# A change to a kernel

A Trainium2 kernel in Tile. Each change is traced through the code before it is run; then its result is given, and at the end why.

## The inputs

From the reference program:

~~~python
D_MODEL = 2048
BATCH = 1
SEQ = 256
DEPTH = 1
DEC_BATCH = 8
DEC_SEQ = 4
PAST_LEN = 2048
PAGE_SIZE = 128
HEAD_DIM = 128
HEADS_PER_GROUP = 4
GROUPS = ((128, 1), (512, 4), (2048, 16))
N_GROUPS = 3
N_ATT_HEADS = N_GROUPS * HEADS_PER_GROUP
ATT_WIDTH = N_ATT_HEADS * HEAD_DIM
ATT_OUT = HEADS_PER_GROUP * HEAD_DIM
BAND = 128
ATT_SCALE = HEAD_DIM ** -0.5
Q_BLOCK = 128
D_CONV = D_MODEL
CONV_W = 3
D_FF = 5632
LN_EPS = 1e-5
ALPHA = (2.0 * DEPTH) ** 0.25
BETA = (8.0 * DEPTH) ** -0.25
kernel_name = 'hybrid_shortconv_dilated_swa_convffn_step'
_drawn_inputs = setup_inputs
def setup_inputs(seed: int = 0) -> dict:
    key = jax.random.key(seed)
    ks = jax.random.split(key, 24)
    f32 = jnp.float32
    def nrm(k, shape, scale):
        return jax.random.normal(k, shape, f32) * scale
    col_scale = jnp.concatenate([jnp.full((sz,), sc, f32) for sz, sc in
                                 zip(_proj_sizes(), (BETA, 1.0, 1.0, 1.0, 1.0, BETA, 1.0, 1.0))])
    w_in = nrm(ks[0], (D_MODEL, sum(_proj_sizes())), D_MODEL ** -0.5) * col_scale
    kv_shape = lambda win: (DEC_BATCH, min(win, PAST_LEN), 2, HEADS_PER_GROUP, HEAD_DIM)
    return {
        'x_prompt': nrm(ks[1], (BATCH, SEQ, D_MODEL), 1.0),
        'x_sample': nrm(ks[2], (DEC_BATCH, DEC_SEQ, D_MODEL), 1.0),
        'state_conv_mix': nrm(ks[3], (DEC_BATCH, CONV_W - 1, D_CONV), 1.0),
        'cache_kv0': nrm(ks[4], kv_shape(GROUPS[0][0]), 1.0),
        'cache_kv1': nrm(ks[5], kv_shape(GROUPS[1][0]), 1.0),
        'cache_kv2': nrm(ks[6], kv_shape(GROUPS[2][0]), 1.0),
        'state_conv_ffn': nrm(ks[7], (DEC_BATCH, CONV_W - 1, D_FF), 1.0),
        'w_in': w_in,
        'w_conv_mix': nrm(ks[8], (CONV_W, D_CONV), CONV_W ** -0.5),
        'w_branch_a': nrm(ks[9], (D_CONV, D_MODEL), BETA * D_CONV ** -0.5),
        'w_branch_b': nrm(ks[10], (ATT_OUT, D_MODEL), BETA * ATT_OUT ** -0.5),
        'w_out': nrm(ks[11], (D_MODEL, D_MODEL), BETA * D_MODEL ** -0.5),
        'ln1_g': 1.0 + nrm(ks[12], (D_MODEL,), 0.02),
        'ln1_b': nrm(ks[13], (D_MODEL,), 0.02),
        'w_up': nrm(ks[14], (D_MODEL, 2 * D_FF), BETA * D_MODEL ** -0.5),
        'w_conv_ffn': nrm(ks[15], (CONV_W, D_FF), CONV_W ** -0.5),
        'w_down': nrm(ks[16], (D_FF, D_MODEL), BETA * D_FF ** -0.5),
        'ln2_g': 1.0 + nrm(ks[17], (D_MODEL,), 0.02),
        'ln2_b': nrm(ks[18], (D_MODEL,), 0.02),
    }
def setup_inputs(seed=0):
    import zlib
    import numpy as np
    out = dict(_drawn_inputs(seed))
    spreads = {}
    factors = {'ln1_g': 7.991, 'ln1_b': 7.592, 'ln2_g': 8.015, 'ln2_b': 8.047}
    for name, (base, spread) in spreads.items():
        noise = np.random.default_rng([zlib.crc32(name.encode()), seed]).standard_normal(out[name].shape)
        drawn = base * np.exp(spread * noise) if base else spread * noise
        out[name] = __import__('jax').numpy.asarray(drawn.astype(out[name].dtype))
    for name, factor in factors.items():
        out[name] = (out[name] * factor).astype(out[name].dtype)
    return out
~~~

## The kernel

This version passes the check below. Parts that the changes do not touch are left out, as marked.

~~~python
import math
from contextlib import ExitStack
import numpy as np
import concourse.bass as bass
import concourse.tile as tile
from concourse import mybir
from concourse._compat import with_exitstack
F32 = mybir.dt.float32
F32R = mybir.dt.float32r
AF = mybir.ActivationFunctionType
ALU = mybir.AluOpType
AX = mybir.AxisListType
PSUM = bass.MemoryType.PSUM
P = 128
D = 2048
KD = D // P
SEQ = 256
NB, NT = 8, 4
NS = NB * NT
T = SEQ + NS
H = T // 2
HG = H + 1
HX = 2 * HG + 2
FF = 5632
KF = FF // P
HK = KD // 2
THIRDS = (16, 16, 12)
NG, NH = 3, 4
DIL = (1, 4, 16)
BAND = 128
SCALE = P**-0.5
EPS = 1e-5
ALPHA = 2.0**0.25
UW = SEQ + 2 + NB * (NT + 2)
YW = UW - 2
BIG = 1e30
SW = NG * P + NG * NS
NC = 4
NI = SEQ // NC
NW = P // NC
NQ = P // 32
MB = 1 + 2 + 2
SLOPE = [[float(np.float32(2.0 ** (-8.0 * (g * NH + j + 1) / (NG * NH)))) for j in range(NH)] for g in range(NG)]
C_ID = 0
C_SB = C_ID + P
C_BM = C_SB + SW
C_TM = C_BM + NB * NS
C_M0 = C_TM + NT
C_M1 = C_M0 + NG * P
C_W = C_M1 + NG * 2 * P
R_WCM = 0
R_WCF = R_WCM + KD * 3
R_LN = R_WCF + KF * 3
R_SM = R_LN + 4 * KD
R_SF = R_SM + KD * 2 * NB
R_W = R_SF + KF * 2 * NB
NB_QKV = 3 * NG * NH
N_CT = 18
N_REST = 48
N_PIECE = 2
N_WARM = 16
PACE = 12, 13
LATER = 3
N_MOVES = 7
N_MOVES_TWO = 9
N_LATE = 3
SUM_R = 0, 1, 2, 3
SUM_ALL = 15, 4, 5, 6, 7, 12, 13, 14
AHEAD = 5
PLAIN = range(8, 12)
OUT_ORDER = (0, 1), (1, 1), (2, 1), (3, 1), (15, 1), (8, 2), (4, 2), (6, 2), (10, 2), (12, 2), (14, 1)
N_FILL = 3, 8
MEAN_HI, MEAN_LO, DEV_HI, DEV_LO = range(0, P, 32)
@with_exitstack
def layer_kernel(ctx: ExitStack, tc: tile.TileContext, ins, outs):
    nc = tc.nc
    pe, dve, act, pool, sp = nc.tensor, nc.vector, nc.scalar, nc.gpsimd, nc.sync
    big = ctx.enter_context(tc.tile_pool(name="big", bufs=1))
    wp = ctx.enter_context(tc.tile_pool(name="wp", bufs=3))
    wk = ctx.enter_context(tc.tile_pool(name="wk", bufs=2))
    ps = ctx.enter_context(tc.tile_pool(name="ps", bufs=5, space=PSUM))
    uid = [0]
    def nm(s):
        uid[0] += 1
        return f"{s}_{uid[0]}"
    def sb(pl, shape, tag, dt=F32, bufs=None):
        return pl.tile(shape, dt, tag=tag, name=nm(tag), bufs=bufs)
    def acc(half=H):
        return sb(ps, [P, half, 2], "acc")
    def h2(ap):
        return ap.rearrange("p (h a) -> p h a", h=2)
    def h3(ap):
        return ap.rearrange("p k (h a) -> p k h a", h=2)
    def t2(ap):
        return ap.rearrange("p (a h) -> p h a", h=2)
    def att(cols=512):
        return sb(ps, [P, cols], "att", bufs=2)
    def f32(ap):
        return ap.bitcast(F32)
    loads = [0]
    w_load = [None]
    steps_on = [False]
    no_sync = mybir.DependencyInfo(mybir.DependencyClass.NoSync, mybir.DependencyReason.DATA)
    def behind(i, after):
        tc.add_manual_dep(i.ins, after.ins.name, no_sync, reason="pace")
    copies = [(outs["o_rest"][n], ins["rest"][n]) for n in range(N_REST)]
    copies += [(outs["o_" + c][n], ins[c][n]) for n in range(N_CT) for c in ("ck", "cv")]
    def copy_rest(after):
        if copies:
            behind(sp.dma_start(*copies.pop()), after)
    w_split = []
    def half_block(st, k0, n):
        hi = sb(wp, [P, HK, P], "whi", F32R, bufs=4)
        lo = sb(wp, [P, HK, P], "wlo", F32R, bufs=4)
        w_split[:] = split(hi[:, :n, :], lo[:, :n, :], st[:, k0 : k0 + n, :])
        return hi, lo, n
    def weight_list():
# ... lines 118 to 134 left out
    def prepare():
        src, nk = next(w_left, (None, 0))
        if nk == 0:
            return
        st = sb(wp, [P, KD, P], "wst")
        src = src.rearrange("p (k c) -> p k c", c=P)
        loads[0] += 1
        for k0 in range(0, nk, HK if loads[0] == 1 else nk):
            k = slice(k0, k0 + (HK if loads[0] == 1 else nk))
            d = sp.dma_start(st[:, k, :], src[:, k])
        n = loads[0]
        w_load[0] = d
        if n >= 20 and n % 10 in (0, 3, 7):
            copy_rest(d)
        w_ready.append([half_block(st, k0, min(HK, nk - k0)) for k0 in range(0, nk, HK)])
    last_mm = [None]
    prompt = [None, 0]
    soon, some_time = [], []
    all_heads = [False]
    n_moves = [N_MOVES]
    def some_moves(n):
        for _ in range(n):
            for todo in (soon, some_time):
                if todo:
                    todo.pop(0)()
                    break
    def prompt_step():
        some_moves(N_LATE if all_heads[0] else n_moves[0])
        if prompt[0]:
            prompt[1] -= 1
            if prompt[1] <= 0:
                prompt[1] = next(prompt[0], None)
                if prompt[1] is None:
                    prompt[0] = None
    def product(x):
        w = w_ready.pop(0)
        if not w_ready:
            prepare()
        if steps_on[0]:
            next(steps, None)
        o = acc(x[0].shape[-1])
        mms(o, w, x)
        prompt_step()
        return o.rearrange("p a h -> p h a")
    def mms(out, w, x):
        nk = sum(n for _, _, n in w)
        k = 0
        for hi, lo, n in w:
            for c in range(n):
                xh_k, xl_k = (t[:, k].rearrange("p h a -> p a h") for t in x)
                pe.matmul(out, hi[:, c, :], xh_k, start=k == 0, stop=False)
                pe.matmul(out, hi[:, c, :], xl_k, start=False, stop=False)
                last_mm[0] = pe.matmul(out, lo[:, c, :], xh_k, start=False, stop=k == nk - 1)
                k += 1
    def split(hi, lo, src):
        return act.copy(hi, src), dve.tensor_tensor(lo, src, f32(hi), ALU.subtract)
    ones_d = sb(big, [P, P], "ones_d", F32R)
    ones_p = sb(big, [P, P], "ones_p", F32R)
    pool.memset(f32(ones_d), 1.0 / D)
    pool.memset(f32(ones_p), 1.0 / P)
    zero = nc.const_aps.tensor(0.0, [P, 1], F32)
    zeros = [zero.bitcast(F32R).broadcast_to([P, n]) for n in (P, T)]
    o = sb(ps, [P, T], "acc")
    for _ in range(N_WARM):
        pe.matmul(o, *zeros, start=True, stop=True)
    xh = sb(big, [P, KD, HX], "xh", F32R)[:, :, : 2 * HG].rearrange("p k (h a) -> p k h a", h=2)
    xl = sb(big, [P, KD, HX], "xl", F32R)[:, :, : 2 * HG].rearrange("p k (h a) -> p k h a", h=2)
    x_in = ins["x"].rearrange("p (k t) -> p k t", t=T)
    xs = sb(big, [P, KD, T], "yah")
    w_ready = []
    w_two = sb(big, [P, 2, KD, P], "dd")
    w_two_hi = sb(big, [P, 2, KD, P], "yal", F32R)
    w_two_lo = [sb(wk, [P, 2, HK, P], "cache", F32R, bufs=3) for _ in range(2)]
    w_in_two = ins["w_in"][0:2].rearrange("b p (k c) -> p b k c", c=P)
# ... lines 209 to 211 left out
    for k0 in range(0, KD, N_PIECE):
        k = slice(k0, k0 + N_PIECE)
        if k0 == N_PIECE:
            i_table = act.copy(sb(wk, [P, 2], "wgb", bufs=2), zero.broadcast_to([P, 2]))
        i_x = (sp if k0 else act).dma_start(xs[:, k], x_in[:, k])
        for b in ((0, 2),) if k0 else ((0, 1), (1, 2)):
            b = slice(*b)
            sp.dma_start(w_two[:, b, k], w_in_two[:, b, k])
        sp.dma_start(w_one[:, k], w_in_one[:, k])
    casts, rests = [], []
    for k0 in range(0, KD, N_PIECE):
        k = slice(k0, k0 + N_PIECE)
        h = slice(k0 % HK, k0 % HK + N_PIECE)
        parts = (
            (xh[:, k, :, :H], xl[:, k, :, :H], xs[:, k].rearrange("p k (a h) -> p k h a", h=2)),
# ... lines 227 to 229 left out
        if k0:
            casts += [act.copy(hi, src) for hi, lo, src in parts]
            rests += [dve.tensor_tensor(lo, src, f32(hi), ALU.subtract) for hi, lo, src in parts]
            continue
        by_k, by_block = ([tuple(t[:, e : e + 1] for t in parts[n]) for e in range(2)] for n in range(2))
        casts += [act.copy(hi, src) for hi, lo, src in by_k + [parts[2]]]
        rests += [dve.tensor_copy(hi, src) for hi, lo, src in by_block]
        rests += [
            dve.tensor_tensor(lo, src, f32(hi), ALU.subtract) for hi, lo, src in by_k + by_block + [parts[2]]
        ]
    for row in (casts, rests):
        for before, i in zip(row, row[1:]):
            behind(i, before)
    x = (xh[:, :, :, :H], xl[:, :, :, :H])
    x_gb = (xh[:, :, :, :HG], xl[:, :, :, :HG])
    def first_three():
        prepare()
        o = [acc() for _ in range(3)]
        def first_w(lo, b, k):
            if b < 2:
                return w_two_lo[k // HK][:, b, k % HK] if lo else w_two_hi[:, b, k]
            return (w_one_lo if lo else w_one_hi)[k // HK][:, k % HK]
        before = None
        for k0 in range(0, KD, N_PIECE):
            for term in range(3):
                for blocks in ((0, 1), (2,)) if k0 else ((0,), (1,), (2,)):
                    for k in range(k0, k0 + N_PIECE):
                        xk = x[term == 1][:, k].rearrange("p h a -> p a h")
                        for b in blocks:
                            i = pe.matmul(
                                o[b], first_w(term == 2, b, k), xk,
                                start=k == 0 and term == 0, stop=k == KD - 1 and term == 2,
                            )
                            if before is not None:
                                behind(i, before)
                            before = i
        return [t.rearrange("p a h -> p h a") for t in o]
    cst = sb(big, [P, C_BM], "cst")
    sel = sb(big, [P, 32], "sel")
    pa = sb(big, [P, KD * T], "yal")
    pa_at = [0]
    def pa_take(n):
        pa_at[0] += n
        return pa[:, pa_at[0] - n : pa_at[0]]
# ... lines 274 to 286 left out
    def in_q(at, n):
        return xs_flat[:, at : at + n * P].rearrange("p (b k) -> p b k", k=P)
    n = NG * SEQ
    p_two = sT, in_q(0, MB)
    homes_two = (o_two, m_all[0], oT), (in_q(n, 2), in_q(n + SEQ, 2), xs_flat[:, n + 2 * SEQ : n + 3 * SEQ])
    prm = sb(big, [P, R_W], "prm")
    ident = cst[:, C_ID : C_ID + P]
    ybh = sb(big, [P, NH, T], "ybh", F32R)
    ybl = sb(big, [P, NH, T], "ybl", F32R)
    qk_s = sb(big, [P, KF, 2 + 2 * NB], "qk_s").rearrange("p k r -> p (k r)")
    q_s, k_s = (
        qk_s[:, c * NG * NH * NS : (c + 1) * NG * NH * NS].rearrange("p (g j r) -> p g j r", g=NG, j=NH)
        for c in range(2)
    )
    v_s = sb(big, [P, NH, NG, NS], "v_s")
    def load_distances():
        for h, c0 in ((0, C_M0), (1, C_M1)):
            nk = (1 + h) * P
            m = ins["cst"][:, c0 : c0 + NG * nk].rearrange("(i c) (g k) -> c i g k", c=NC, g=NG)
            for c in range(NC):
                at = slice(c * NW, (c + 1) * NW)
                behind(sp.dma_start(m_near[h][at], m[c, :, 0]), w_load[0])
                behind(sp.dma_start(m_all[h][at], m[c, :, 1:]), w_load[0])
        for h in range(2):
            for c in range(NC):
                at = slice(c * NW, (c + 1) * NW)
                pool.tensor_copy(
                    m_far[at, h, :, : (1 + h) * NW], m_all[h][at].rearrange("p g (i c) -> p c g i", c=NC)[:, c]
                )
    def in_a_row(row):
        for before, i in zip(row, row[1:]):
            behind(i, before)
    def turned(out, src, n_in=P, n_out=P):
        for b in range(0, n_in, 32):
            for a in range(0, n_out, 32):
                behind(dve.transpose(out[b : b + 32, :, a : a + 32], src[a : a + 32, :, b : b + 32]), w_split[1])
            yield
    def to_features(j, o_two, o_squares, oT):
        squares(o_squares, o_two)
        for c in range(NC):
            to = oT.rearrange("p (a h i c) -> p a c h i", a=2, h=2, c=NC // 2)[:, c % 2, c // 2]
            for d in range(0, P, 32):
                move(some_time, (c * 32, d), to[d : d + 32], o_squares[c * 32 : (c + 1) * 32, :, d : d + 32], True)
        some_time.append(lambda: split(h2(ybh[:, j])[:, :, :P], h2(ybl[:, j])[:, :, :P], h2(oT)))
    o_next = []
    def far_keys(h, g):
        at = (1 + h) * P + (g - 1) * NI
        return slice(at, at + (1 + h) * NW)
    def output_row():
        row = []
        for j, v, p, sums, homes in o_next:
            po = sb(ps, [P, SEQ], "acc")
# ... lines 339 to 350 left out
        return row
    def squares(out, src):
        behind(dve.transpose(out, src), w_split[1])
    def move(todo, quadrants, out, src, on_dve=False):
        if len(set(quadrants)) == 1:
            pool.tensor_copy(out, src)
        elif on_dve:
            todo.append(lambda: behind(dve.tensor_copy(out, src), w_split[1]))
        else:
            todo.append(lambda: behind(act.copy(out, src), w_split[0]))
    def moved(out, src, on_dve=False):
        for a in range(0, P, 32):
            for b in range(0, P, 32):
                move(soon, (a, b), out[b : b + 32, :, a : a + 32], src[a : a + 32, :, b : b + 32], on_dve)
# ... lines 365 to 367 left out
        row = [last_mm[0]]
        for n, (j, kT, k_class) in enumerate(heads):
            s3[n] += [near_two[:, n * 2 * P : (n + 1) * 2 * P], sb(ps, [P, 3 * P], *(("att", F32, 2), ("long", F32, 1))[n])]
# ... lines 371 to 388 left out
    def no_keys():
        pool.memset(s_half[0][:, P:].rearrange("p (g k) -> p g k", g=NG - 1)[:, :, NW:], -BIG)
# ... lines 391 to 401 left out
        sums = []
# ... lines 403 to 410 left out
    def values(vT):
        squares(v_squares[:, :2], vT[:, 0, :SEQ].rearrange("p (b k) -> p b k", b=2))
        for g in range(1, NG):
            squares(
                v_squares[:, 2:, (g - 1) * NI : g * NI].rearrange("p c (h i) -> p c h i", i=32),
                vT[:, g, :SEQ].rearrange("p (h i c) -> p c h i", h=2, c=NC),
            )
    def first_head(vT):
        values(vT)
        moved(v_two[0], v_squares)
        yield 1
# ... lines 422 to 424 left out
        sums = [softmax(0, s3[0])]
# ... lines 426 to 443 left out
        sums = softmax(j, s3[0])
# ... lines 445 to 464 left out
    def far_tile(tile, w, sums, b):
        n = NH // 2
        rows = slice(b * NT, (b + 1) * NT)
        for h in range(2):
            j = slice(h * n, (h + 1) * n)
            t = tile[:, h * n_half : (h + 1) * n_half]
            yield t, t, w[:, j, rows], sums[:, j, :, rows].rearrange("p j q t -> p j t q")
    def near_tile(tile, w, sums, t, b0):
        n = NB // 4
        for h in range(2):
            b = slice(b0 + h * n, b0 + (h + 1) * n)
            yield (
                halves[h], tile[:, h * n_half : (h + 1) * n_half],
                w.rearrange("p j (b t) -> p t b j", t=NT)[:, t, b],
                sums.rearrange("p j q (b t) -> p t b j q", t=NT)[:, t, b],
            )
    def weighted(part, on_act):
        out, t, w, _ = part
        n = w.shape[1], w.shape[2], P
        o, t = (a.rearrange("p (a b c) -> p a b c", a=n[0], b=n[1]) for a in (out, t))
        if on_act:
            for a in range(n[0]):
                for b in range(n[1]):
                    behind(act.activation(o[:, a, b], t[:, a, b], AF.Copy, scale=w[:, a, b : b + 1]), w_split[0])
            return
        behind(pool.tensor_tensor(o, t, w.unsqueeze(3).broadcast_to([P, *n]), ALU.mult), w_split[1])
    def folded(part):
        t, _, _, out = part
        behind(dve.tensor_reduce(
            out, t.rearrange("p (a b q c) -> p a b q c", a=out.shape[1], b=out.shape[2], c=32), AX.X, ALU.add,
            apply_transpose=True,
        ), w_split[1])
    def sample_steps():
# ... lines 498 to 503 left out
        sums_k, sums_v = (
            [sw[i][:, at * n : (at + 1) * n].rearrange("p (j q r) -> p j q r", j=NH, q=NQ) for i, at in where]
            for where in (((1, 0), (0, 0), (0, 1)), ((0, 1), (1, 0), (1, 1)))
        )
        by_key = sw[1][:, n : n + NG * P]
        def by_row(t):
            return t.rearrange("p (j r) -> p j r", j=NH)
        def four_parts(out, sums, **flags):
            return [
                pe.matmul(by_row(out[q * 32 : (q + 1) * 32]), sel, sums[:, :, q], **flags) for q in range(NQ)
            ]
        ps_s = []
        def key_sums():
            pk = att(NG * P)
            row = []
            for g in range(NG):
                row += four_parts(pk[:, g * P : (g + 1) * P], sums_k[g], start=True, stop=True)
            some_moves(len(soon + some_time))
            all_heads[0] = True
            row = output_row() + row
            ps_s.append(att(NG * NS))
            row += [
                pe.matmul(
                    ps_s[0][j * NS : (j + 1) * NS, k * NS : (k + 1) * NS], q_s[:, k, j, :],
                    k_s[:, k, j, :], start=True, stop=True,
                )
                for k in range(NG) for j in range(NH)
            ]
            in_a_row([last_mm[0]] + row)
            act.copy(by_key, pk)
        def by_fours(blocks):
            todo = blocks()
            return lambda: next(todo, None)
        def scores_by_row():
            yield from turned(*(t[:, : NG * P].rearrange("p (g k) -> p g k", g=NG) for t in (s, by_key)))
        def scores():
            dve.tensor_tensor(s[:, : NG * P], s[:, : NG * P], sbias[:, : NG * P], ALU.add)
            dve.tensor_tensor(s[:, NG * P :], ps_s[0], sbias[:, NG * P :], ALU.add)
            st = sb(wk, [P, 4], "st", bufs=4)
            dve.reduce_max(st[:, 0:1], s, AX.X)
            dve.tensor_scalar_mul(st[:, 1:2], st[:, 0:1], -SCALE)
            act.activation(s, s, AF.Exp, bias=st[:, 1:2], scale=SCALE, accum_out=st[:, 2:3])
            dve.reciprocal(st[:, 3:4], st[:, 2:3])
            dve.tensor_scalar_mul(s, s, st[:, 3:4])
        def weights_by_key():
            blocks = sw[1][:, : (NG + 1) * P].rearrange("p (g k) -> p g k", k=P)
            for b in range(0, P, 32):
                n = NG + (b < NG * NS)
                yield from turned(s_key[b : b + 32, :n], blocks[:, :n, b : b + 32], 32)
        def new_values():
            yield from turned(vn, v_s.rearrange("p j g r -> p j (g r)"), NG * NS)
        def prompt_features():
            some_moves(len(some_time))
        def output():
            po = att(P)
            row = [last_mm[0]]
            for g in range(NG):
                row += four_parts(po, sums_v[g], start=g == 0, stop=g == NG - 1)
                if g == 0:
                    for j in range(NH):
                        at = slice(j * NS, (j + 1) * NS)
                        row += [
                            pe.matmul(
                                po[b : b + 32, at], vn[:, j, b : b + 32], sTn[:, at], start=False, stop=False,
                            )
                            for b in range(0, P, 32)
                        ]
            in_a_row(row)
            split(*(h3(t)[:, :, :, P:] for t in (ybh, ybl)), po.rearrange("p (j a h) -> p j h a", j=NH, h=2))
        for i, o in enumerate(range(0, P, 32)):
            if i == 1:
                dve.tensor_tensor(sel, ident[:, :32], ident[:, 32:64], ALU.add)
            elif i:
                dve.tensor_tensor(sel, sel, ident[:, o : o + 32], ALU.add)
        todo = {}
        def at(n, what, *args):
            todo.setdefault(n, []).append((what, args))
        tiles = {}
        def load(which, n):
            tiles[which, n] = t = sb(wk, [P, 2048], "cache", bufs=3)
            behind(sp.dma_start(t, ins[which][n]), w_load[0])
        parts = {}
        def multiply(u, h, which, n, t):
            w, sums = (q_s, sums_k) if which == "ck" else (sT.rearrange("p g (j r) -> p g j r", j=NH), sums_v)
            if h:
                pass
            elif n < 2:
                parts[u] = list(near_tile(tiles[which, n], w[:, 0], sums[0], t, n * NB // 2))
            else:
                g, b = 1 + (n - 2) // NB, (n - 2) % NB
                parts[u] = list(far_tile(tiles[which, n], w[:, g], sums[g], b))
            weighted(parts[u][h], h == 1)
        def fold(u, h):
            folded(parts[u][h])
# ... lines 598 to 601 left out
        for which, order in (("ck", far + near), ("cv", near + far)):
            for i, (n, t) in enumerate(order):
                for h in range(2):
                    when = now + (2 * i + h) * PACE[0] // PACE[1]
# ... lines 606 to 620 left out
        at(when + 3, output)
        first = {load: 0, fold: 1, scores: 3}
        for n in range(when + 4):
            for what, args in sorted(todo.get(n, ()), key=lambda a: first.get(a[0], 2)):
                what(*args)
            yield
    steps = sample_steps()
    q_first = first_three()
    for j in range(NH):
        for g in range(NG):
            q = (q_first.pop(0) if q_first else product(x)).rearrange("p h a -> p (a h)")
            act.copy(
                q_all[:, j, g].rearrange("p (h c i) -> p h c i", h=2, c=NC),
                q[:, :SEQ].rearrange("p (h i c) -> p h c i", h=2, c=NC),
            )
            act.copy(q_s[:, g, j], q[:, SEQ:])
            if j == 1 and g == 1:
                load_distances()
            elif j == 1:
                for dst, src in ((prm, ins["prm"]),) if g else ((cst, ins["cst"][:, :C_BM]),):
                    behind(sp.dma_start(dst, src), w_load[0])
            steps_on[0] = j * NG + g >= NH * NG - 1 - LATER
    for j in range(NH):
        kT, vT = (kv[:, j % 2, c] for c in range(2))
        k_class = []
        for g in range(NG):
            for t in (kT, vT):
                o = product(x).rearrange("p h a -> p a h")
                act.copy(t[:, g, :].rearrange("p (a h) -> p a h", h=2), o)
                if g and t is kT:
                    k = sb(wk, [P, YW], "cy", bufs=2) if j else sb(wk, [P, UW + 2], "u", bufs=2)
                    k_class.append(k[:, :SEQ].rearrange("p (c i) -> p c i", c=NC))
                    act.copy(k_class[-1], o.rearrange("p a h -> p (a h)")[:, :SEQ].rearrange("p (i c) -> p c i", c=NC))
        pool.tensor_copy(k_s[:, :, j, :], kT[:, :, SEQ:])
        pool.tensor_copy(v_s[:, j], vT[:, :, SEQ:])
# ... lines 656 to 664 left out
    def conv_in(u, state):
        pool.memset(u[:, 0:2], 0.0)
        tail = u[:, SEQ + 2 :].rearrange("p (b r) -> p b r", b=NB)
        pool.tensor_copy(tail[:, :, 0:2], prm[:, state : state + 2 * NB].rearrange("p (b r) -> p b r", b=NB))
        return u[:, 2 : SEQ + 2], tail[:, :, 2:]
    def conv(u, w0):
        y = sb(wk, [P, YW], "cy", bufs=2)
        act.activation(y, u[:, :YW], AF.Copy, scale=prm[:, w0 : w0 + 1])
        for i in (1, 2):
            dve.scalar_tensor_tensor(y, u[:, i : i + YW], prm[:, w0 + i : w0 + i + 1], y, ALU.mult, ALU.add)
        return y
    def of_tokens(p, s):
        return t2(p), s.rearrange("p b (r h) -> p h b r", h=2)
    def of_halves(t):
        return t[:, :, :P], t[:, :, P:].rearrange("p h (b r) -> p h b r", b=NB)
    def last_rows(dst, u):
        pool.tensor_copy(dst[:, 0:2], u[:, SEQ : SEQ + 2])
        return pool.tensor_copy(
            dst[:, 2:].rearrange("p (b r) -> p b r", b=NB),
            u[:, SEQ + 2 :].rearrange("p (b r) -> p b r", b=NB)[:, :, NT:],
        )
    def gated(out, y, o, add=None):
        yt = y[:, SEQ : SEQ + NB * (NT + 2)].rearrange("p (b r) -> p b r", b=NB)
        for a, b, c in zip(of_halves(h2(out)), of_tokens(y[:, :SEQ], yt[:, :, 2:]), of_halves(o)):
            if add is None:
                dve.tensor_tensor(a, b, c, ALU.mult)
            elif len(a.shape) == 3:
                dve.scalar_tensor_tensor(a, c, add, b, ALU.add, ALU.mult)
            else:
                for h in range(2):
                    dve.scalar_tensor_tensor(a[:, h], c[:, h], add, b[:, h], ALU.add, ALU.mult)
    cm = sb(big, [P, KD, 2 + 2 * NB], "cm")
    for i in range(KD):
        ph = product(x)
        h = sb(wk, [P, T], "h", bufs=2)
        act.copy(h2(h), ph)
        pc = product(x)
        u = sb(wk, [P, UW + 2], "u", bufs=2)
        up, us = conv_in(u[:, :UW], R_SM + i * 2 * NB)
        for a, b, c in zip(of_tokens(up, us), of_halves(h2(h)), of_halves(pc)):
            dve.tensor_tensor(a, b, c, ALU.mult)
        last_rows(cm[:, i], u[:, :UW])
        y = conv(u, R_WCM + i * 3)
        pb = product(x)
        if i == 0:
            yah, yal = (sb(big, [P, KD, T], n, F32R) for n in ("yah", "yal"))
        ya = sb(wk, [P, T], "ya", bufs=2)
        gated(ya, y, pb)
# ... lines 713 to 715 left out
    for i in range(KD):
        pg = product(x)
        sg = sb(wk, [P, T], "h", bufs=2)
        act.activation(h2(sg), pg, AF.Sigmoid)
        o = product((h3(yah), h3(yal)))
        dve.tensor_tensor(h2(ma[:, i]), h2(sg), o, ALU.mult)
    for _ in steps:
        pass
    steps_on[0] = False
    mxh = sb(big, [P, KD, T], "yah", F32R)
    mxl = sb(big, [P, KD, T], "yal", F32R)
    for i in range(KD):
        pg = product(x)
        sg = sb(wk, [P, T], "h", bufs=2)
        act.activation(h2(sg), pg, AF.Sigmoid)
        o = product((h3(ybh), h3(ybl)))
        m = sb(wk, [P, T], "ya", bufs=2)
        dve.tensor_tensor(h2(m), h2(sg), o, ALU.mult)
        pool.tensor_tensor(m, m, ma[:, i], ALU.add)
        split(mxh[:, i], mxl[:, i], m)
    dd = sb(big, [P, KD, T], "dd")
    lw = sb(wk, [P, 7, T], "cache", bufs=3)
    class Norm:
        def __init__(self, g, b, tail):
            self.g, self.b, self.tail = g, b, tail
            self.s1, self.s2, self.c = (lw[:, k] for k in range(3))
        def first(self, d):
            hi = sb(wk, [P, T], "ya", F32R, bufs=2)
            act.copy(hi, d)
            p = att(T)
            pe.matmul(p, ones_p, hi, start=True, stop=True)
            act.copy(h2(self.c) if self.tail else self.c, t2(p) if self.tail else p)
            dve.tensor_tensor(d, d, p, ALU.subtract)
        def add(self, i, d):
            last = i == KD - 1
            q = self.s2 if i == 0 else sb(wk, [P, T], "cy", bufs=2)
            act.activation(q, d, AF.Square)
            i_sum = None
            if i == 0:
                i_sum = pool.tensor_copy(self.s1, d)
            elif not last or not self.tail:
                pool.tensor_tensor(self.s1, self.s1, d, ALU.add)
                i_sum = pool.tensor_tensor(self.s2, self.s2, q, ALU.add)
            if i == KD - 2:
                act.activation(lw[:, 3, 0:1], q[:, 0:1], AF.Abs_reciprocal_sqrt)
            if i == KD - 1 - self.tail:
                self.w = w = sb(big, [P, 4, T], "ybl", F32R)
                split(w[:, 0:2], w[:, 2:4], lw[:, 0:2])
            if last:
                p = self.p1, self.p2 = att(T), att(T)
                row = [last_mm[0]]
                for k in range(4):
                    row.append(
                        pe.matmul(p[k % 2], ones_d, self.w[:, k], start=k < 2, stop=k >= 2 and not self.tail)
                    )
                if self.tail:
                    row += [pe.matmul(o, f32(ones_d), e, start=False, stop=True) for o, e in zip(p, (d, q))]
                in_a_row(row)
                last_mm[0] = row[-1]
            return i_sum
        def at(self, c, i):
            return prm[:, c + i : c + i + 1]
        def finish(self):
            mu, v, r, t = (lw[:, k] for k in range(3, 7))
            act.copy(mu, self.p1)
            act.activation(t, self.p1, AF.Square)
            dve.scalar_tensor_tensor(v, self.p2, EPS, t, ALU.add, ALU.subtract)
            act.activation(r, v, AF.Abs_reciprocal_sqrt)
            dve.tensor_tensor(t, r, r, ALU.mult)
            dve.scalar_tensor_tensor(t, t, -0.5, v, ALU.mult, ALU.mult)
            dve.scalar_tensor_tensor(r, t, 1.5, r, ALU.add, ALU.mult)
            dve.scalar_tensor_tensor(mu, mu, -1.0, r, ALU.mult, ALU.mult)
            self.r, self.nmr = r, mu
        def factors(self, w):
            g, b = (prm[:, c : c + KD] for c in (self.g, self.b))
            n = KD // 4
            for i in range(0, KD, n):
                k = slice(i, i + n)
                f = sb(wk, [P, n, P], "sw", F32R, bufs=1)
                pool.memset(f32(f), 0.0)
                act.activation(f[:, :, MEAN_HI], g[:, k], AF.Copy, scale=-1.0)
                act.activation(f[:, :, MEAN_LO], g[:, k], AF.Copy, scale=-1.0)
                dve.scalar_tensor_tensor(
                    f[:, :, MEAN_HI + 1], g[:, k], -1.0, f32(f[:, :, MEAN_HI]), ALU.mult, ALU.subtract
                )
                act.copy(f[:, :, DEV_HI], b[:, k])
                act.copy(f[:, :, DEV_LO], b[:, k])
                dve.tensor_tensor(f[:, :, DEV_HI + 1], b[:, k], f32(f[:, :, DEV_HI]), ALU.subtract)
                yield
                p = att(n * P).rearrange("p (k c) -> p k c", k=n)
                for _ in turned(p, f32(f)):
                    pass
                yield
                act.copy(w[:, k], p)
        def prepare(self, i, d, hi, lo):
            return act.activation(hi, d, AF.Copy, scale=self.at(self.g, i)), dve.scalar_tensor_tensor(
                lo, d, self.at(self.g, i), f32(hi), ALU.mult, ALU.subtract
            )
        def finish_out(self, dh, dl, d_plain, w, rows, d_last, g_last, y, out):
            mu, t, r = (lw[:, k] for k in range(2, 5))
            mean, v = self.p1, self.p2
            r0 = sb(ps, [P, T], "acc")
            in_act = [act.activation(t, mean, AF.Square), act.copy(mu, mean)]
            def lower(at, src):
                return dve.tensor_tensor(rows[at : at + 32], src[at : at + 32], f32(rows[at : at + 32]), ALU.subtract)
            in_act.append(act.copy(rows[: MEAN_LO + 32], mean[: MEAN_LO + 32]))
            in_dve = [dve.scalar_tensor_tensor(v, v, EPS, t, ALU.add, ALU.subtract)]
            in_dve.append(lower(MEAN_LO, mean))
            in_act.append(act.activation(r0, v, AF.Abs_reciprocal_sqrt))
            in_act.append(act.activation(t, r0, AF.Square))
            in_dve.append(dve.scalar_tensor_tensor(t, t, -0.5, v, ALU.mult, ALU.mult))
            in_dve.append(dve.scalar_tensor_tensor(r, t, 1.5, r0, ALU.add, ALU.mult))
            in_pe = [last_mm[0]]
            idle = sb(ps, [P, T], "long", bufs=1)
            def fill(n):
                in_pe.extend(pe.matmul(idle, ident_r, dh[:, 0], start=True, stop=True) for _ in range(n))
            def parts(i):
                o = sb(ps, [P, T], "acc")
                if i == KD - 1:
                    in_pe.append(pe.matmul(o, g_last, d_last, start=True, stop=False))
                else:
                    in_pe.append(pe.matmul(o, ident_r, dh[:, i], start=True, stop=False))
                    in_pe.append(pe.matmul(o, ident_r, dl[:, i], start=False, stop=False))
                return o
            def product_r(i, o):
                in_dve.append(dve.tensor_tensor(y[:, i], o, r, ALU.mult))
            early = [(i, parts(i)) for i in SUM_R]
            fill(N_FILL[0])
            in_pe += [pe.matmul(o, w[:, i], rows, start=False, stop=True) for i, o in early]
            fill(N_FILL[1])
            dev = mean
            for n, (i, o) in enumerate(early):
                if n == 2:
                    in_dve.append(dve.tensor_tensor(dev, v, r, ALU.mult))
                    i_dev = act.copy(rows[DEV_HI:], dev[DEV_HI:])
                product_r(i, o)
            in_dve.append(lower(DEV_LO, dev))
            def complete(i, o):
                in_pe.append(pe.matmul(o, w[:, i], rows, start=False, stop=True))
                product_r(i, o)
            late = [(i, parts(i)) for i in SUM_ALL[:AHEAD]]
            for o in late[: AHEAD - 1]:
                complete(*o)
            for n, i in enumerate(SUM_ALL[AHEAD:], AHEAD - 1):
                late.append((i, parts(i)))
                complete(*late[n])
            complete(*late[-1])
            in_pool = []
            for b, op in ((mu, ALU.subtract), (r, ALU.mult)):
                for k0 in range(0, len(PLAIN), 2):
                    k = d_plain[:, k0 : k0 + 2]
                    in_pool.append(pool.tensor_tensor(k, k, b.unsqueeze(1).broadcast_to([P, 2, T]), op))
            for k0, n in OUT_ORDER:
                for i in range(k0, k0 + n):
                    if i in SUM_R:
                        in_act.append(act.activation(y[:, i], y[:, i], AF.Identity, bias=self.at(self.b, i)))
                        if i == SUM_R[1]:
                            in_act.append(i_dev)
                    elif i in PLAIN:
                        in_act.append(act.activation(
                            y[:, i], d_plain[:, i - PLAIN[0]], AF.Identity, bias=self.at(self.b, i),
                            scale=self.at(self.g, i),
                        ))
                sp.dma_start(out[:, k0 : k0 + n, :], y[:, k0 : k0 + n, :])
            for row in (in_act, in_dve, in_pool, in_pe):
                in_a_row(row)
    n1 = Norm(R_LN, R_LN + KD, False)
    for i in range(KD):
        o = product((h3(mxh), h3(mxl)))
        xf = sb(wk, [P, T], "h", bufs=2)
        pool.tensor_tensor(h2(xf), f32(x[0][:, i]), f32(x[1][:, i]), ALU.add)
        if i == 0:
            dve.scalar_tensor_tensor(h2(dd[:, i]), h2(xf), ALPHA, o, ALU.mult, ALU.add)
            n1.first(dd[:, i])
            for c in range(2):
                split(xh[:, :, c, H], xl[:, :, c, H], prm[:, R_LN + c * KD : R_LN + (c + 1) * KD])
        else:
            dve.scalar_tensor_tensor(xf, xf, ALPHA, n1.c, ALU.mult, ALU.subtract)
            dve.tensor_tensor(h2(dd[:, i]), h2(xf), o, ALU.add)
        act.activation(x[0][:, i], h2(dd[:, i]), AF.Copy, scale=n1.at(n1.g, i))
        dve.scalar_tensor_tensor(
            x[1][:, i], h2(dd[:, i]), n1.at(n1.g, i), f32(x[0][:, i]), ALU.mult, ALU.subtract
        )
        n1.add(i, dd[:, i])
    n1.finish()
    def normed(o):
        w = sb(wk, [P, 2], "wgb", bufs=2)
        act.copy(w, o[:, :, H])
        t = sb(wk, [P, T], "h", bufs=2)
        dve.tensor_tensor(h2(t), o[:, :, :H], h2(n1.r), ALU.mult)
        dve.scalar_tensor_tensor(t, n1.nmr, w[:, 0:1], t, ALU.mult, ALU.add)
        return h2(t), w[:, 1:2]
    cf = sb(big, [P, KF, 2 + 2 * NB], "qk_s")
    f = 0
    n2 = Norm(R_LN + 2 * KD, R_LN + 3 * KD, True)
    n2_w = sb(wk, [P, KD, P], "cache", F32R, bufs=3)
    factors = n2.factors(n2_w)
    ident_r = sb(big, [P, P], "v_s", F32R)
    act.copy(ident_r, ident)
    sums = []
    for part, nf in enumerate(THIRDS):
        gh = sb(big, [P, KD, T], "yah", F32R)
        gl = sb(big, [P, KD, T], "yal", F32R)
        for k in range(nf):
            pa = product(x_gb if part == 0 else x)
            u = sb(wk, [P, UW + 2], "u", bufs=2)
            up, us = conv_in(u[:, :UW], R_SF + f * 2 * NB)
            if part == 0:
                pa, b1 = normed(pa)
                for a, b in zip(of_tokens(up, us), of_halves(pa)):
                    act.activation(a, b, AF.Identity, bias=b1)
            else:
                for a, b in zip(of_tokens(up, us), of_halves(pa)):
                    act.copy(a, b)
            i_rows = last_rows(cf[:, f], u[:, :UW])
            y = conv(u, R_WCF + f * 3)
# ... lines 932 to 942 left out
            if part == 0:
                with tc.issue_after(i_rows.ins):
                    pool.tensor_tensor(dd[:, k], dd[:, k], n1.r, ALU.mult)
                    pool.tensor_tensor(dd[:, k], dd[:, k], n1.nmr, ALU.add)
                act.activation(dd[:, k], dd[:, k], AF.Identity, bias=n1.at(n1.b, k), scale=n1.at(n1.g, k))
        if f == KF:
            sp.dma_start(outs["o_cf"].rearrange("p (k r) -> p k r", k=KF), cf)
        if f == KF:
            dh, dl = (sb(big, [P, KD, T], n, F32R) for n in ("xh", "xl"))
            n2_rows = sb(big, [P, T], "ybh", F32R)
            pool.memset(f32(n2_rows[DEV_HI:]), 0.0)
            g_last = sb(wk, [P, P], "ya", bufs=2)
            act.activation(g_last, ident, AF.Copy, scale=n2.at(n2.g, KD - 1))
            d_plain = sb(wk, [P, len(PLAIN), T], "sw", bufs=1)
        for i in range(KD):
            o = product((h3(gh), h3(gl)))
            if part == 0:
                for i_x, *before in zip(split(x[0][:, i], x[1][:, i], h2(dd[:, i])), last_split, w_split):
                    for b in before:
                        behind(i_x, b)
                dve.scalar_tensor_tensor(h2(dd[:, i]), h2(dd[:, i]), ALPHA, o, ALU.mult, ALU.add)
            elif f < KF:
                dve.tensor_tensor(h2(dd[:, i]), h2(dd[:, i]), o, ALU.add)
            else:
                if i > 0:
                    i_c = pool.tensor_tensor(dd[:, i], dd[:, i], n2.c, ALU.subtract)
                    if i > 2:
                        behind(i_c, sums[i - 3])
                by_sum = i not in PLAIN
                d = sb(wk, [P, T], "h", bufs=2) if by_sum else d_plain[:, i - PLAIN[0]]
                dve.tensor_tensor(
                    d.rearrange("p (a h) -> p a h", h=2), dd[:, i].rearrange("p (h a) -> p a h", h=2),
                    o.rearrange("p h a -> p a h"), ALU.add,
                )
                if i == 0:
                    n2.first(d)
                sums.append(n2.add(i, d))
                if by_sum and i < KD - 1:
                    n2.prepare(i, d, dh[:, i], dl[:, i])
    yf = sb(big, [P, KD, T], "yah")
    y_out = outs["o_y"].rearrange("p (k t) -> p k t", k=KD)
    n2.finish_out(dh, dl, d_plain, n2_w, n2_rows, d, g_last, yf, y_out)
def _constants():
# ... lines 986 to 993 left out
    slopes = np.array(SLOPE, np.float64)
    row = np.arange(P)
    rj, rb, rt = row // NS, row % NS // NT, row % NT
    for g in range(NG):
        i = np.arange(P)
# ... lines 999 to 1001 left out
        else:
            dist = np.broadcast_to(DIL[g] * (P - i)[None, :], (P, P))
            ok = np.ones((P, P), bool)
        v = -slopes[g][rj][:, None] * dist / SCALE
# ... lines 1006 to 1015 left out
def _blocks(w, order=None):
    k, n = w.shape
    b = w.reshape(k // P, P, n // P, P).transpose(2, 1, 0, 3)
    if order is not None:
        b = b[order]
    return np.ascontiguousarray(b).reshape(-1, P, k)
def _by_feature(a, k):
    a = a.reshape(-1, k, P)
    return a.transpose(2, 1, 0).reshape(P, -1)
def _shapes():
    return {
        "o_y": (P, KD * T),
        "o_k": (NH, P, NG * T),
        "o_v": (NH, P, NG * T),
        "o_cm": (P, KD * (2 + 2 * NB)),
        "o_cf": (P, KF * (2 + 2 * NB)),
        "o_ck": (N_CT, P, 2048),
        "o_cv": (N_CT, P, 2048),
        "o_rest": (N_REST, P, 2048),
    }
# ... lines 1036 to 1088 left out
def _collect(r):
    y = r["o_y"].reshape(P, KD, T).transpose(2, 1, 0).reshape(T, D)
    def rows(o, k):
        o = o.reshape(P, k, 2 + 2 * NB).transpose(2, 1, 0).reshape(2 + 2 * NB, k * P)
        return o[:2].reshape(1, 2, k * P), o[2:].reshape(NB, 2, k * P)
    cm_p, cm_s = rows(r["o_cm"], KD)
    cf_p, cf_s = rows(r["o_cf"], KF)
    kv = np.stack([r[n].reshape(NH, P, NG, T).transpose(2, 3, 0, 1) for n in ("o_k", "o_v")], axis=2)
    new = kv[:, SEQ:].reshape(NG, NB, NT, 2, NH, P)
# ... lines 1098 to 1105 left out
    def old(n):
        k = ck[n : n + NB].reshape(NB, P, NH, 4, P).transpose(0, 4, 3, 2, 1)
        v = cv[n : n + NB].reshape(NB, P, NH, 4, P).transpose(0, 1, 3, 2, 4)
        return np.stack([k, v], axis=3)
# ... lines 1110 to 1112 left out
    )
    kv_s = [np.concatenate([o[:, NT:], new[g]], axis=1) for g, o in enumerate((old0, old1, old2))]
    return (
        y[:SEQ].reshape(1, SEQ, D),
# ... lines 1117 to 1128 left out
def kernel(**inputs):
# ... lines 1130 to 1133 left out
    for name, a in _lay_out(inputs).items():
        a = np.ascontiguousarray(a)
        arrays[f"in_{name}"] = a
        ins[name] = nc.dram_tensor(f"in_{name}", a.shape, F32, kind="ExternalInput").ap()
    for name, shape in _shapes().items():
        outs[name] = nc.dram_tensor(f"out_{name}", shape, F32, kind="ExternalOutput").ap()
# ... lines 1140 to 1145 left out
~~~

## The check

Each version is built for the chip and then run in the instruction-level simulator with its race detector on. The run must end, and the outputs must be finite and agree with the reference within bounds. A version can fail by a data race, a semaphore race, a deadlock, NaN or inf, wrong values, a read of memory that it has not written, or a refusal by the build. The simulator fills memory that was never written with NaN and refuses most reads of bytes that still belong to an earlier tile. Tile gives a tile its slot at its first write; tiles of one tag take their slots in the order in which the code first writes them, while other ready work may be reordered; a deadlock over slots is found when the kernel is built. The race detector takes semaphore waits and drains, with what follows from them, as order. Queue order serves between TensorE's matmuls and transposes, except in the row-tile case below; on another engine it does not order a compute instruction's write after an earlier compute instruction's read, whatever the distance. It also counts as data races, when nothing orders them, two engines on one PSUM bank and 32-partition quadrant, reads included; two matmuls from different row tiles of one tiling mode into one bank and quadrant; and two Pool instructions in which different Q7 cores both read or both write the same 16 partitions, the cores being counted from each operand's start partition. A wait on an engine's compute instruction covers its earlier compute instructions. Most reads of SBUF or PSUM bytes last written under another tensor's name are refused, padding included.

## Change 1, to the kernel above

~~~diff
--- before.py
+++ after.py
@@ -66,10 +66,11 @@
 N_LATE = 3
 SUM_R = 0, 1, 2, 3
 SUM_ALL = 15, 4, 5, 6, 7, 12, 13, 14
-AHEAD = 5
+AHEAD = 3
 PLAIN = range(8, 12)
-OUT_ORDER = (0, 1), (1, 1), (2, 1), (3, 1), (15, 1), (8, 2), (4, 2), (6, 2), (10, 2), (12, 2), (14, 1)
-N_FILL = 3, 8
+OUT_ORDER = (0, 1), (1, 1), (2, 1), (3, 1), (15, 1), (4, 2), (6, 2), (12, 2), (8, 2), (14, 1), (10, 2)
+N_FILL = 6
+TQ = T // NQ
 MEAN_HI, MEAN_LO, DEV_HI, DEV_LO = range(0, P, 32)
 @with_exitstack
 def layer_kernel(ctx: ExitStack, tc: tile.TileContext, ins, outs):
@@ -758,18 +759,31 @@
                 i_sum = pool.tensor_tensor(self.s2, self.s2, q, ALU.add)
             if i == KD - 2:
                 act.activation(lw[:, 3, 0:1], q[:, 0:1], AF.Abs_reciprocal_sqrt)
-            if i == KD - 1 - self.tail:
-                self.w = w = sb(big, [P, 4, T], "ybl", F32R)
+            if last and not self.tail:
+                w = sb(big, [P, 4, T], "ybl", F32R)
                 split(w[:, 0:2], w[:, 2:4], lw[:, 0:2])
-            if last:
                 p = self.p1, self.p2 = att(T), att(T)
                 row = [last_mm[0]]
                 for k in range(4):
-                    row.append(
-                        pe.matmul(p[k % 2], ones_d, self.w[:, k], start=k < 2, stop=k >= 2 and not self.tail)
-                    )
-                if self.tail:
-                    row += [pe.matmul(o, f32(ones_d), e, start=False, stop=True) for o, e in zip(p, (d, q))]
+                    row.append(pe.matmul(p[k % 2], ones_d, w[:, k], start=k < 2, stop=k >= 2))
+                in_a_row(row)
+                last_mm[0] = row[-1]
+            elif last:
+                self.p1 = att(T)
+                self.quarters = att(TQ + T), sb(ps, [P, TQ + T], "long", bufs=1)
+                row = [last_mm[0]]
+                def by_quarters(k, src, **flags):
+                    for c in range(NQ):
+                        row.append(pe.matmul(
+                            self.quarters[k][c * 32 : (c + 1) * 32, :TQ], f32(ones_d[:, :32]),
+                            src[:, c * TQ : (c + 1) * TQ], **flags,
+                        ))
+                row.append(pe.matmul(self.p1, f32(ones_d), self.s1, start=True, stop=False))
+                for k, src in enumerate((self.s1, self.s2)):
+                    by_quarters(k, src, start=True, stop=False)
+                by_quarters(0, d, start=False, stop=True)
+                row.append(pe.matmul(self.p1, f32(ones_d), d, start=False, stop=True))
+                by_quarters(1, q, start=False, stop=True)
                 in_a_row(row)
                 last_mm[0] = row[-1]
             return i_sum
@@ -812,21 +826,30 @@
                 lo, d, self.at(self.g, i), f32(hi), ALU.mult, ALU.subtract
             )
         def finish_out(self, dh, dl, d_plain, w, rows, d_last, g_last, y, out):
-            mu, t, r = (lw[:, k] for k in range(2, 5))
-            mean, v = self.p1, self.p2
-            r0 = sb(ps, [P, T], "acc")
-            in_act = [act.activation(t, mean, AF.Square), act.copy(mu, mean)]
+            mu, r = lw[:, 2], lw[:, 4]
+            t, r0, r_q, dev_q = (lw[:, 3, k * TQ : (k + 1) * TQ] for k in range(4))
+            mean, ((mean_q, dev), (v, r_all)) = self.p1, ((k[:, :TQ], k[:, TQ:]) for k in self.quarters)
             def lower(at, src):
                 return dve.tensor_tensor(rows[at : at + 32], src[at : at + 32], f32(rows[at : at + 32]), ALU.subtract)
+            in_act = [act.activation(t, mean_q, AF.Square)]
             in_act.append(act.copy(rows[: MEAN_LO + 32], mean[: MEAN_LO + 32]))
             in_dve = [dve.scalar_tensor_tensor(v, v, EPS, t, ALU.add, ALU.subtract)]
             in_dve.append(lower(MEAN_LO, mean))
             in_act.append(act.activation(r0, v, AF.Abs_reciprocal_sqrt))
             in_act.append(act.activation(t, r0, AF.Square))
             in_dve.append(dve.scalar_tensor_tensor(t, t, -0.5, v, ALU.mult, ALU.mult))
-            in_dve.append(dve.scalar_tensor_tensor(r, t, 1.5, r0, ALU.add, ALU.mult))
+            in_dve.append(dve.scalar_tensor_tensor(r_q, t, 1.5, r0, ALU.add, ALU.mult))
+            in_dve.append(dve.tensor_tensor(dev_q, v, r_q, ALU.mult))
+            in_act.append(act.copy(mu, mean))
             in_pe = [last_mm[0]]
-            idle = sb(ps, [P, T], "long", bufs=1)
+            idle = sb(ps, [P, T], "acc")
+            def to_rows(out, src, first=0):
+                for c in range(NQ):
+                    for m in range(first, P, 32):
+                        in_pe.append(pe.matmul(
+                            out[m : m + 32, c * TQ : (c + 1) * TQ], ident[:, c * 32 : c * 32 + 1].broadcast_to([P, 32]),
+                            src, start=True, stop=True,
+                        ))
             def fill(n):
                 in_pe.extend(pe.matmul(idle, ident_r, dh[:, 0], start=True, stop=True) for _ in range(n))
             def parts(i):
@@ -840,16 +863,18 @@
             def product_r(i, o):
                 in_dve.append(dve.tensor_tensor(y[:, i], o, r, ALU.mult))
             early = [(i, parts(i)) for i in SUM_R]
-            fill(N_FILL[0])
+            fill(N_FILL)
             in_pe += [pe.matmul(o, w[:, i], rows, start=False, stop=True) for i, o in early]
-            fill(N_FILL[1])
-            dev = mean
-            for n, (i, o) in enumerate(early):
-                if n == 2:
-                    in_dve.append(dve.tensor_tensor(dev, v, r, ALU.mult))
-                    i_dev = act.copy(rows[DEV_HI:], dev[DEV_HI:])
-                product_r(i, o)
+            to_rows(r_all, r_q)
+            to_rows(dev, dev_q, DEV_HI)
+            in_act.append(act.copy(r[:, : T // 2], r_all[:, : T // 2]))
+            in_dve.append(dve.tensor_copy(r[:, T // 2 :], r_all[:, T // 2 :]))
+            in_act.append(act.copy(rows[DEV_HI:], dev[DEV_HI:]))
+            for o in early[:2]:
+                product_r(*o)
             in_dve.append(lower(DEV_LO, dev))
+            for o in early[2:]:
+                product_r(*o)
             def complete(i, o):
                 in_pe.append(pe.matmul(o, w[:, i], rows, start=False, stop=True))
                 product_r(i, o)
@@ -869,8 +894,6 @@
                 for i in range(k0, k0 + n):
                     if i in SUM_R:
                         in_act.append(act.activation(y[:, i], y[:, i], AF.Identity, bias=self.at(self.b, i)))
-                        if i == SUM_R[1]:
-                            in_act.append(i_dev)
                     elif i in PLAIN:
                         in_act.append(act.activation(
                             y[:, i], d_plain[:, i - PLAIN[0]], AF.Identity, bias=self.at(self.b, i),
~~~

### Trace

1. Hunks in order.
- Constants: AHEAD 5 to 3, OUT_ORDER reordered, N_FILL a single 6, TQ = 288 // 4 = 72.
- `Norm.add`: the tail path drops the "ybl" split. It takes `p1 = att(T)` and `quarters` = one "att" tile and one "long" tile of [128, 360] fp32. New fp32 matmuls read `s1`, `s2`, `d`, `q`.
- `finish_out` head: `t, r0, r_q, dev_q` become slices of `lw[:, 3]`; `mean_q, dev` lie in quarters[0], `v, r_all` in quarters[1]; `r0` leaves PSUM.
- `idle` moves from "long" to "acc"; new `to_rows` with a broadcast column of `ident` as stationary operand.
- `r` is copied out of `r_all` by ScalarE and VectorE, one half each; `rows[DEV_HI:]` is copied from `dev`.
- The `i_dev` append is removed.

2. PSUM space. Each quarters tile is 360 × 4 = 1440 bytes, inside one 2 KiB bank. Tags stay acc 5 + att 2 + long 1 = 8 banks. Nothing grows.

3. Slots of "att" and "long". `p1` and quarters[0] take the two "att" slots. The previous printed holders are the `factors` tiles and `p` of `n2.first`, released after the `act.copy` and subtract at i = 0. "long" was held by a score tile of the attention part; its readers are in left-out lines and are not guessed at. Quarters[1] replaces `idle` as the tail's single "long" tile.

4. Slots of "acc": does moving `idle` there close a cycle? The four `early` tiles take four slots and `idle` the fifth, after the product `o` of i = 15 has been read by the add that forms `d`. `idle` is released after six fills. `late` = tiles 15, 4, 5. Tile 15 takes the slot of `idle`, and tiles 4 and 5 take slots freed by `product_r` of 0 and 1. These need `r`, which needs `to_rows`, and `to_rows` stands in `in_pe` before `late`. `late[:2]` completes 15 and 4. The loop starts at n = 2: append 6, complete late[2] = 5; n = 3: append 7, complete 6; n = 6: append 14, complete late[6] = 13; `late[-1]` = 14. All eight tiles complete once, and no wait points backwards.

5. Chains `in_act` and `in_dve`. ACT: square t, copy rows, r0, square, copy mu, copy r low, copy rows DEV. DVE: v, lower(MEAN_LO), t, r_q, dev_q, copy r high, products. PE's early finishing matmuls read `rows` and wait for lower(MEAN_LO); the ACT copy into `rows[DEV_HI:]` comes after `to_rows(dev)`, which follows those reads on PE. The edges run one way, so the build finds no cycle. With `i_dev` now in `in_act` directly, its removal drops no ordering.

6. Accumulation in `add`. `by_quarters` writes partitions c·32 to c·32+31, columns 0:72, with `start=True` per quadrant. The Trainium skill, "PSUM — Partial Sum Buffer", states that a first matmul clears bits only in its bank and written quadrants, so the four groups are independent. The second pass adds `d` or `q` with the bits still set. `s1`, `s2` hold i = 0..14, because `elif not last or not self.tail` skips i = 15. Quadrant c then holds mean and mean square of tokens 72c..72c+71. All matmuls have K = 128, one row tile, so queue order serves.

7. Are `s1`, `s2` legal and written? They are `lw[:, 0]`, `lw[:, 1]`, fp32 in SBUF, written by `pool.tensor_copy(self.s1, d)` and the Square at i = 0. `f32(ones_d[:, :32])` is fp32 against an fp32 moving operand, both starting at partition 0, output at 0/32/64/96.

8. Scratch in `lw[:, 3]`. `t` = 0:72, `r0` = 72:144, `r_q` = 144:216, `dev_q` = 216:288, each written before its first read. `scalar_tensor_tensor(v, v, EPS, t)`, the `-0.5` step and `tensor_tensor(dev_q, v, r_q)` each take one PSUM input; the `r_q` step takes two SBUF inputs, both from partition 0. `mu = lw[:, 2]` overwrites `n2.c`, last read by Pool at i = 15, in the same tile, where Tile tracks the write after read.

9. `to_rows` values. The stationary operand has ones in row 32c for all 32 columns, so out[m + j, 72c + n] = src[32c, n], the value of token 72c + n. c = 0 fills columns 0:72, c = 3 fills 216:288 of the view, which is tile columns 288:360. For `r_all`, m = 0, 32, 64, 96 covers all partitions. For `dev`, m = 64, 96 covers exactly what `dev[DEV_HI:]` and `lower(DEV_LO, dev)` (96:128) read. Each `start=True` clears bits, not data, so earlier columns, `v` and `mean_q` survive. `dev_q = v·r_q` is the former `dev`. The token order is that of `d`, as before. A broadcast stationary operand with step 0 is new in fp32; the Trainium skill does not say it is refused, so a build refusal stays a small open risk.

10. Bank conflicts. Does PE write `r_all` while VectorE reads `v` in the same bank? `to_rows(r_all, r_q)` depends on `r_q` by data, but `dev_q` still reads `v` afterwards. Then `act.copy(r[:, :144], r_all[:, :144])` and `dve.tensor_copy(r[:, 144:], r_all[:, 144:])` read one bank on all four quadrants. The Trainium skill, "PSUM — Partial Sum Buffer", counts read against read and disjoint columns as a collision, so both pairs need an order. Both pairs lie within one tile, `self.quarters[1]`, outside any `tile_critical`, and Tile's bank tracker serialises a same-bank pair of two engines within a tensor. The matmul waits for `dev_q`, and the VectorE copy waits for the ScalarE copy; both follow code order and add no cycle. The same holds for `act.copy(mu, mean)` after `lower(MEAN_LO, mean)` in `p1`, and for ACT then DVE on `dev`.

11. Early tiles. They read `rows` with DEV rows still zero from `pool.memset(f32(n2_rows[DEV_HI:]), 0.0)` and get their bias from the Identity activation. Late tiles read `rows` after `lower(DEV_LO, dev)`.

12. OUT_ORDER covers 0, 1, 2, 3, 15, 4–5, 6–7, 12–13, 8–9, 14, 10–11: all sixteen once. PLAIN tiles read `mu` and `r`, both written in full.

13. Weighing. No certain fault was found: slots, accumulation groups, indices and first writes all close. The riskiest new access is the split read of `r_all` by two engines, together with PE's write beside the read of `v`; it is closed by both views coming from the one tile `sb(ps, [P, TQ + T], "long", bufs=1)`. The residual risks are a refusal of the broadcast operand or of fp32 column tiles, then a race. The version is expected to pass.

Verdict before the run: it passes the check (chance of passing: 77 in 100).

### Result

The version passed the check.

## Why change 1 passed

A near version failed with a data race:

~~~text
PsumBankConflict: PSUM bank conflict (core 0): PE WRITE(long_2251_20347) and the earlier PE WRITE(long_2251_20347) both use PSUM bank 7, partitions 0-31, and nothing orders them: the earlier instruction is PE instruction #13919 and engine PE is only synchronized with PE instructions through #13900. PSUM collision: two Tensor Engine matmuls from different row tiles (stationary operands at SBUF partitions 0 and 32, tiling mode 32x128) write the same PSUM bank quadrant (partitions 0-127 and 0-127) without ordering. The PE array runs different row tiles of one tiling mode concurrently; on trn2 this is NRT error 1004 (PSUM_COLLISION) at 4 or more fp32 columns per matmul and silently wrong sums at [cut]
~~~

From that version to this one:

~~~diff
--- before.py
+++ after.py
@@ -844,11 +844,11 @@
             in_pe = [last_mm[0]]
             idle = sb(ps, [P, T], "acc")
-            def to_all(out, src):
+            def to_rows(out, src, first=0):
                 for c in range(NQ):
-                    at = slice(c * 32, (c + 1) * 32)
-                    in_pe.append(pe.matmul(
-                        out[:, c * TQ : (c + 1) * TQ], ident[at, c * 32 : c * 32 + 1].broadcast_to([32, P]),
-                        src[at], start=True, stop=True,
-                    ))
+                    for m in range(first, P, 32):
+                        in_pe.append(pe.matmul(
+                            out[m : m + 32, c * TQ : (c + 1) * TQ], ident[:, c * 32 : c * 32 + 1].broadcast_to([P, 32]),
+                            src, start=True, stop=True,
+                        ))
             def fill(n):
                 in_pe.extend(pe.matmul(idle, ident_r, dh[:, 0], start=True, stop=True) for _ in range(n))
@@ -866,6 +866,6 @@
             fill(N_FILL)
             in_pe += [pe.matmul(o, w[:, i], rows, start=False, stop=True) for i, o in early]
-            to_all(r_all, r_q)
-            to_all(dev, dev_q)
+            to_rows(r_all, r_q)
+            to_rows(dev, dev_q, DEV_HI)
             in_act.append(act.copy(r[:, : T // 2], r_all[:, : T // 2]))
             in_dve.append(dve.tensor_copy(r[:, T // 2 :], r_all[:, T // 2 :]))
~~~

The weakest place was `to_rows`, which spreads the per-quarter values over the partitions with several matmuls into one PSUM bank. The rule is printed in the check and repeated in the message: two matmuls from different row tiles of one tiling mode may not write one bank and quadrant without ordering. The Trainium skill, "PSUM — Partial Sum Buffer", agrees.

The near version's `to_all` sliced both operands by `at`: `ident[at, ...]` and `src[at]`, 32 partitions each, starting at 0, 32, 64 and 96. That gave four row tiles, each writing all 128 partitions of `out`. The message names "long", which is `self.quarters[1]` and holds `r_all`, and stationary partitions 0 and 32. The pair is therefore likely c = 0 and c = 1 of `to_all(r_all, r_q)`. `in_a_row` adds only `no_sync` edges, and queue order does not serve across row tiles.

This version passes `ident[:, c * 32 : c * 32 + 1].broadcast_to([P, 32])` and the whole `src`. Every matmul contracts over 128 partitions from partition 0, so there is one row tile and only the column tile `m` varies. That costs 16 matmuls for `r_all` and 8 for `dev`. The identity column still selects row 32c, so the values match. The chip: not run.

The trace in hindsight. The forecast was right, but it named the wrong riskiest access: step 13 chose the two-engine read of `r_all`. No step tested `to_rows` for row tiles. Step 6 made that test for `by_quarters` only, and step 9 described the full-height operand without drawing the conclusion.

Step 5 is false in "The edges run one way": they run both ways, as with VectorE's `v` after ScalarE's `t` and ScalarE's `r0` after `v`. They form no cycle.

Step 3 rested on left-out lines for the earlier "long" tile. The result settles the broadcast operand, the fp32 column tiles and the same-bank pairs of step 10, for the build and simulator only.

To carry over. When a change adds several matmuls into one PSUM tile, check the start partition and height of each stationary operand. Slices of 32 partitions at different starts are different row tiles and, in one tiling mode and without ordering, collide in a shared bank and quadrant, while full-height operands from partition 0 are one row tile that queue order serves.
